# A change to a kernel

A Trainium2 kernel in Tile. Each change is traced through the code before it is run; then its result is given, and at the end why.

## The inputs

From the reference program:

~~~python
D_MODEL = 1024
BATCH = 1
SEQ = 1024
DEPTH = 1
DEC_BATCH = 8
DEC_SEQ = 1
PAST_LEN = 8192
PAGE_SIZE = 128
HEAD_DIM = 64
C_RWKV = 3 * D_MODEL // 8
C_HGRN = 3 * D_MODEL // 8
C_LRU = D_MODEL - C_RWKV - C_HGRN
D_MIX = C_RWKV + C_HGRN + C_LRU
RWKV_HEADS = C_RWKV // HEAD_DIM
HGRN_HEADS = C_HGRN // HEAD_DIM
HGRN_KDIM = 64
HGRN_FDIM = HGRN_HEADS * HGRN_KDIM
HGRN_CHUNK = 64
LRU_BLOCKS = 4
LRU_BLOCK = C_LRU // LRU_BLOCKS
CONV_WIDTH = 4
LRU_C = 8.0
W_LORA = 64
A_LORA = 64
G_LORA = 128
RWKV_COLS = 3 * C_RWKV + W_LORA + A_LORA + G_LORA
HGRN_COLS = 2 * HGRN_FDIM + 2 * C_HGRN
LRU_COLS = 2 * C_LRU
C_IN = RWKV_COLS + HGRN_COLS + LRU_COLS
D_FF = 4 * D_MODEL
NORM_EPS = 1e-6
GN_EPS = 64e-5
kernel_name = 'hybrid_rwkv7_hgrn2_rglru_decode_step'
F32 = jnp.float32
_first_inputs = setup_inputs
_narrow_inputs = setup_inputs
~~~

The reference program's inputs, by name, type and shape:

~~~text
x_prompt: float32 [1, 1024, 1024]
x_sample: float32 [8, 1, 1024]
state_wkv: float32 [1, 8, 6, 64, 64]
state_shift: float32 [1, 8, 1024]
state_hgrn: float32 [1, 8, 6, 64, 64]
state_lru: float32 [1, 8, 256]
state_conv: float32 [1, 8, 3, 256]
norm1_g: float32 [1, 1024]
w_in: float32 [1, 1024, 3456]
mu_shift: float32 [1, 1408]
rwkv_w0: float32 [1, 384]
rwkv_w_up: float32 [1, 64, 384]
rwkv_a0: float32 [1, 384]
rwkv_a_up: float32 [1, 64, 384]
rwkv_g_up: float32 [1, 128, 384]
rwkv_k_k: float32 [1, 384]
rwkv_k_a: float32 [1, 384]
rwkv_r_k: float32 [1, 6, 64]
rwkv_ln_w: float32 [1, 384]
rwkv_ln_b: float32 [1, 384]
hgrn_lb: float32 [1, 384]
hgrn_norm_g: float32 [1, 384]
lru_conv_w: float32 [1, 4, 256]
lru_conv_b: float32 [1, 256]
lru_wa: float32 [1, 4, 64, 64]
lru_ba: float32 [1, 256]
lru_wx: float32 [1, 4, 64, 64]
lru_bx: float32 [1, 256]
lru_lambda: float32 [1, 256]
w_out: float32 [1, 1024, 1024]
norm2_g: float32 [1, 1024]
mlp_w1: float32 [1, 1024, 4096]
mlp_w2: float32 [1, 4096, 1024]
final_g: float32 [1024]
~~~

## The kernel

This version passes the check below. Parts that the changes do not touch are left out, as marked.

~~~python
import math
from contextlib import ExitStack
import concourse.bass as bass
import concourse.tile as tile
from concourse import mybir
from concourse.masks import make_identity
from concourse._compat import with_exitstack
F32 = mybir.dt.float32
F32R = mybir.dt.float32r
I32 = mybir.dt.int32
AF = mybir.ActivationFunctionType
ALU = mybir.AluOpType
AX = mybir.AxisListType
PSUM = bass.MemoryType.PSUM
P = 128
D = 1024
KT = 8
T = 1024
NB = 8
TS = T + NB
TP = TS + NB
CH = ((0, 512), (512, 256), (768, 264))
HT = 512
HW = HT + NB
QT = 256
NQ = QT // 64
C = 64
NCK = HT // C
EPS = 1e-6
GN_EPS = 64e-5
DECAY = 0.5 * math.exp(-0.5)
FF = 4096
FB = 4
RPM, HPM = 6, 8
L_EV, L_OPS, D1, D2, D3, D4, D5, D6, D7, D8, D9, D10, D11, D12, D13, D14, D15, D16, D17, D18, D19, D20, D21, D22, D23, D24, D25, D26, D27, D28, D29, D30, D31, D32, D33, D34, D35, D36, D37, D38, D39, D40, D41, D42, L_N0, L_RB = 1.59, 2.88, 2, 10.6, 3.9, 1.6, 1.6, 1.6, 6.4, 1.6, 0.5, 1.6, 4.5, 2.08, 2.6, 1.6, 1.6, 1.4, 1.4, 3.04, 6, 1.6, 1.5, 3, 1.45, 2, 3, 0.8, 2, 2.6, 4, 4, 4, 1.6, 1.6, 6.31, 1.6, 3.3, 3, 0.99, 9.63, 1.6, 2.2, 1.1, 7.82, 0.54
N_WARM = 10
FIRST = tuple(f"in{col}_0" for col in (1152, 1280))
PRI = [-100, 0, 0, 300, 300, 300, 100, 300]
ORDER = [[(x[0], int(x[1])) for x in half.split()] for half in ("r0 w0 l0 h0 r1 l1 h1 r2 h2", "w0 r0 h0 r1 h1 l0 r2 h2 l1")]
NFB = FF // (FB * P)
COL_R, COL_K, COL_V, COL_WA, COL_G = 0, 384, 768, 1152, 1280
COL_HQ, COL_HF, COL_HI, COL_HG = 1408, 1792, 2176, 2560
COL_LX, COL_LG = 2944, 3200
@with_exitstack
def kernel_body(ctx: ExitStack, tc: tile.TileContext, i, o):
    nc = tc.nc
    V, S, G, PE = nc.vector, nc.scalar, nc.gpsimd, nc.tensor
    act = S.activation
    const = ctx.enter_context(tc.tile_pool(name="const", bufs=1))
    psum = ctx.enter_context(tc.tile_pool(name="psum", bufs=1, space=PSUM))
    wpool = ctx.enter_context(tc.tile_pool(name="wpool", bufs=2))
    PS_BUFS = {"big": 2, "ra": 2, "ch": 1, "o": 1, "h": 2}
    def ps(tag, name):
        return psum.tile([P, 512], F32, tag=tag, name=name, bufs=PS_BUFS[tag])
    now = [0.0]
    done = {}
    def mm(out, lhsT, rhs, start=True, stop=True):
        n, m = rhs.free_size(), lhsT.free_size()
        now[0] += n / 2400 if rhs.dtype == F32R else 0.19 if n < 16 else max(n, m) / (600 if m > 64 else 800)
        PE.matmul(out, lhsT, rhs, start=start, stop=stop)
    def tr(out, in_, idn):
        now[0] += 0.11
        PE.transpose(out, in_, idn)
    def ev(key, delay=1.5):
        done[key] = now[0] + delay
    def weave(streams, filler, to_the_end=False):
        live = [[g, 0.0, None, p] for g, p in zip(streams + [filler], PRI)]
        fill = live[-1]
        def ready(s):
            if s[2] is not None:
                if callable(s[2]):
                    if not s[2]():
                        return None
                    s[1], s[2] = now[0], None
                elif s[2] in done:
                    s[1], s[2] = max(s[1], done[s[2]]), None
                else:
                    return None
            return s[1]
        while live if to_the_end else len(live) > 1:
            r = [(ready(s), q, s) for q, s in enumerate(live)]
            r = [x for x in r if x[0] is not None]
            assert r, [s[2] for s in live]
            c = [x for x in r if x[2] is not fill and x[0] <= now[0]] or [x for x in r if x[2] is fill and x[0] <= now[0]]
            if not c:
                now[0] = min(x[0] for x in r)
                continue
            s = min(c)[2]
            try:
                with tc.high_priority(offset=s[3]):
                    w = next(s[0])
            except StopIteration:
                live.remove(s)
                continue
            if isinstance(w, (int, float)):
                s[1] = now[0] + w
            else:
                s[1], s[2] = now[0], w
    def bc(ap, shape):
        return ap.to_broadcast(shape)
    mhalf = const.tile([P, 32], F32, name="mhalf")
    G.memset(mhalf, -0.5)
    def rpow(ap):
        e = mhalf[0:ap.shape[0], 0:ap.free_size()]
        G.tensor_tensor(ap, ap, e if len(ap.shape) == 2 else e.rearrange("p (a b) -> p a b", b=ap.shape[2]), op=ALU.pow)
    mixp = ctx.enter_context(tc.tile_pool(name="mixp", bufs=1, side="right"))
    mix = [mixp.tile([P, TP], F32, name=f"mix{k}") for k in range(KT)]
    XC = ((0, HT), (HT, HT + 2 * NB))
    vt = const.tile([P, i["vecs"].shape[1]], F32, name="vt")
    nc.scalar.dma_start(vt, i["vecs"])
    def x_cols(k, hf):
        return mix[k][:, XC[hf][0]:XC[hf][0] + XC[hf][1]]
    def x_load(hf, ks=range(KT), place=lambda ins: ins):
        for k in ks:
            place(nc.sync.dma_start(x_cols(k, hf), i["xt"][k * P:(k + 1) * P, XC[hf][0]:XC[hf][0] + XC[hf][1]]))
    ident = const.tile([P, P], F32, name="ident")
    make_identity(nc, ident)
    bones = const.tile([P, P], F32, name="bones")
    G.memset(bones, 0.0)
    for h in range(2):
        G.memset(bones[h * 64:h * 64 + 64, h * 64:h * 64 + 64], 1.0)
    bones2 = bones.rearrange("p (h c) -> p h c", c=64)[:, :, 0]
    cmask = const.tile([P, 9, 64], F32, name="cmask")
    id64, smask, lmask = cmask[:, 0, :], cmask[:, 1:3, :], cmask[:, 3:9, :]
    rmask = const.tile([P, NQ, C], F32, name="rmask")
    G.memset(rmask, 1.0)
    G.memset(rmask[:, :, 0:1], 0.0)
    rmask_f = rmask.rearrange("p c t -> p (c t)")
    ones = const.tile([P, 1], F32, name="ones")
    V.memset(ones, 1.0)
    def lm(l, n):
        return bc(lmask[:, l, None, :].bitcast(I32), [P, n, 64])
    at = {}
    nrow = 0
    for name, n in zip((x for x, _ in VECS), (8, 11, 3, 3, 3, 3, 3, 3, 3, 3, 3, 8, 2, 2, 2, 2, 8)):
        at[name] = nrow
        nrow += n
    def vec(name, k, n=1):
        return vt[:, at[name] + k:at[name] + k + n]
    def derived(name, src, n, m, a):
        t = const.tile([P, n], F32, name=name)
        V.tensor_scalar(t, vec(src, 0, n), m, a, op0=ALU.mult, op1=ALU.add)
        return t
    omm = derived("omm", "mu", 11, -1.0, 1.0)
    hw0 = derived("hw0", "w0", 3, 0.5, 0.0)
    ha0 = derived("ha0", "a0", 3, 0.5, 0.0)
    hka = derived("hka", "ka", 3, 0.5, 0.0)
    omka = derived("omka", "ka", 3, -0.5, 1.0)
    hhg = derived("hhg", "hg", 3, 0.5, 0.0)
    hba = derived("hba", "ba", 2, 0.5, 0.0)
    hbx = derived("hbx", "bx", 2, 0.5, 0.0)
    lb = const.tile([P, 3], F32, name="lb")
    lb2 = const.tile([P, 3], F32, name="lb2")
    fA = const.tile([P, 3], F32, name="fA")
    fB = const.tile([P, 3], F32, name="fB")
    V.tensor_tensor(lb, vec("lb", 0, 3), vec("lb", 0, 3), op=ALU.subtract)
    act(lb, lb, AF.Exp)
    V.reciprocal(lb2, lb)
    V.tensor_tensor(lb, lb, lb2, op=ALU.mult)
    V.tensor_tensor(lb, lb, lb, op=ALU.subtract)
    V.tensor_scalar(fA, lb, -0.5, 0.5, op0=ALU.mult, op1=ALU.add)
    V.tensor_scalar(fB, lb, 0.5, 0.5, op0=ALU.mult, op1=ALU.add)
    nfA = const.tile([P, 3], F32, name="nfA")
    V.tensor_scalar(nfA, fA, -1.0, None, op0=ALU.mult)
    sp2 = const.tile([P, 2], F32, name="sp2")
    sp_e = const.tile([P, 2], F32, name="sp_e")
    sp_q = const.tile([P, 2], F32, name="sp_q")
    sp_s = const.tile([P, 2], F32, name="sp_s")
    V.tensor_scalar(sp_q, vec("lam", 0, 2), -1.0, None, op0=ALU.mult)
    V.tensor_tensor(sp_s, sp_q, vec("lam", 0, 2), op=ALU.max)
    act(sp_e, sp_s, AF.Exp, scale=-1.0)
    V.tensor_scalar(sp_s, sp_e, 2.0, None, op0=ALU.add)
    V.reciprocal(sp_s, sp_s)
    V.tensor_tensor(sp_e, sp_e, sp_s, op=ALU.mult)
    V.tensor_tensor(sp_s, sp_e, sp_e, op=ALU.mult)
    V.memset(sp2, 1.0 / 19.0)
    for n in range(17, 0, -2):
        V.tensor_tensor(sp2, sp2, sp_s, op=ALU.mult)
        V.tensor_scalar(sp2, sp2, 1.0 / n, None, op0=ALU.add)
    V.tensor_tensor(sp2, sp2, sp_e, op=ALU.mult)
    V.tensor_scalar(sp_q, sp_q, 0.0, 2.0, op0=ALU.max, op1=ALU.mult)
    V.scalar_tensor_tensor(sp2, sp2, 4.0, sp_q, op0=ALU.mult, op1=ALU.add)
    nsp2 = const.tile([P, 2], F32, name="nsp2")
    V.tensor_scalar(nsp2, sp2, -2.0, None, op0=ALU.mult)
    waup = const.tile([P, 384], F32, name="waup")
    gup = const.tile([P, 384], F32, name="gup")
    small = ctx.enter_context(tc.tile_pool(name="small", bufs=2))
    def inv_root(src, n, scale, eps, name):
        a = small.tile([P, 32], F32, tag="ir", name=f"ir_{name}", bufs=4)
        V.tensor_scalar(a[:, :n], src, scale, eps, op0=ALU.mult, op1=ALU.add)
        rpow(a[:, :n])
        return a
    def head_inv_root(sq, n, name, tag, floor, tmp):
        pc = ps(tag, f"pc_{name}")
        nt = n // P
        for t in range(nt):
            mm(pc[:, 2 * t:2 * t + 2], sq[:, t * P:(t + 1) * P], bones2)
        a = small.tile([P, 2 * nt], F32, tag="ir_kk", name=f"ir_{name}", bufs=1)
        V.tensor_scalar(a, pc[:, :2 * nt], floor, None, op0=ALU.max)
        rpow(a)
        V.tensor_copy(tmp.rearrange("p (x c) -> p x c", c=64), bc(a[:, :, None], [P, 2 * nt, 64]))
        yield D1
        pb = ps(tag, f"pb_{name}")
        for t in range(nt):
            tr(pb[:, t * P:(t + 1) * P], tmp[:, t * P:(t + 1) * P], ident)
        return pb[:, 0:n]
    def load_w(src, name, kt=KT, wpool=wpool, dst=None, parts=1):
        raw = wpool.tile([P, kt, P], F32, tag=f"raw{kt}", name=f"raw_{name}", bufs=2)
        wh, wl = dst or (wpool.tile([P, kt, P], F32R, tag=f"{q}{kt}", name=f"{q}_{name}", bufs=2) for q in ("wh", "wl"))
        for g in range(parts):
            ks = slice(g * kt // parts, (g + 1) * kt // parts)
            nc.sync.dma_start(raw[:, ks], src[:, ks])
            act(wh[:, ks], raw[:, ks], AF.Copy)
            if name in FIRST:
                V.tensor_tensor(wl[:, ks], raw[:, ks], wh[:, ks], op=ALU.subtract)
            else:
                act(wl[:, ks], wh[:, ks].bitcast(F32), AF.Copy, scale=-1.0)
                G.dma_start(wl[:, ks], src[:, ks], accum_op=ALU.add)
        return wh, wl
    def dense_steps(out, wh, wl, xh, xl, ks=range(KT), first=True, last=True):
        n = 0
        for k in ks:
            for a, b in ((wh, xh), (wh, xl), (wl, xh)):
                mm(out, a[:, k, :], b(k), start=first and n == 0, stop=last and n == 3 * len(ks) - 1)
                n += 1
                if n % 2 == 0:
                    yield 0.0
    def run(steps):
        for _ in steps:
            pass
    def dense(*args, **kw):
        run(dense_steps(*args, **kw))
    phase1 = ExitStack()
    xnp = ctx.enter_context(tc.tile_pool(name="xnp", bufs=1))
    rwp = phase1.enter_context(tc.tile_pool(name="rwp", bufs=1))
    phase0 = ExitStack()
    hgp = phase0.enter_context(tc.tile_pool(name="hgp", bufs=1, side="right"))
    xh, xl = [], []
    def warm(n):
        pt = ps("big", "warm")
        for _ in range(n):
            mm(pt[:, 0:P], ident, ident)
    def norm1(hf):
        n = HT + hf * NB
        pc = ps("h", f"xc{hf}")
        nt = 4 + hf
        a = small.tile([P, 8], F32, tag="ir_x", name=f"ir_x{hf}", bufs=1)
        G.memset(a, 1.0)
        for k in range(KT):
            x = x_cols(k, hf)[:, :n]
            tag = ("xc", "b", "att", "kh", "qe", "kt", "kq", "kq")[k] if hf == 0 else "kq" if k else "xc"
            sq = hgp.tile([P, HW if tag in ("xc", "kq") else HT], F32, tag=tag, name=f"xsq{hf}_{k}", bufs=2 if tag == "kq" else 1)[:, :n]
            if hf == 0 and k < 4:
                G.tensor_tensor(sq, x, x, op=ALU.mult)
            elif hf == 0:
# ... lines 256 to 263 left out
        for t in range(nt):
            w = min(P, n - t * P)
            mm(pc[0:w, t:t + 1], acc[:, t * P:t * P + w], ones)
        V.tensor_scalar(a[:, 0:4], pc[:, 0:4], 1.0 / D, EPS, op0=ALU.mult, op1=ALU.add)
# ... lines 268 to 272 left out
        for t in range(nt):
            w = min(P, n - t * P)
            mm(rbs[t // 4][:, t % 4 * P:t % 4 * P + w], bc(a[0:w, t:t + 1], [w, P]), ident[0:w, 0:w])
        if hf == 0:
# ... lines 277 to 279 left out
        rs = hgp.tile([P, HW], F32, tag="kq", name="xrb", bufs=2)
# ... lines 281 to 286 left out
    def xn_cols(hf):
        n = XC[hf][1]
        xh[:] = [xnp.tile([P, HT + 16], F32R, tag=f"xh{k}", name=f"xh{k}") for k in range(KT)]
        xl[:] = [xnp.tile([P, HT + 16], F32R, tag=f"xl{k}", name=f"xl{k}") for k in range(KT)]
        for k in range(KT):
            g = vec("g1", k) if hf == 0 else 1.0
            act(xh[k][:, :n], x_cols(k, hf), AF.Identity, scale=g)
            V.scalar_tensor_tensor(xl[k][:, :n], x_cols(k, hf), g, xh[k][:, :n].bitcast(F32), op0=ALU.mult, op1=ALU.subtract)
    def shift_out():
        sh = small.tile([P, KT, 1 + NB], F32, tag="sh", name="sh", bufs=1)
        for k in range(KT):
            G.tensor_copy(sh[:, k, :], mix[k][:, T - 1:TS])
        nc.gpsimd.dma_start(o["shift"], sh)
    HCH = (((0, 512),), ((0, 256), (256, 264)))
    free = {"pm": RPM, "hpm": HPM}
    def take(tag):
        yield lambda: free[tag] > 0
        free[tag] -= 1
    ahead = []
    def ask_w():
        if ahead:
            nxt = ahead[0]()
            ahead[0] = lambda: nxt
    def next_w(ask=True):
        w = ahead.pop(0)()
        if ask:
            ask_w()
        return w
    rb0 = mix[dict(r=0, h=3, l=6)[ORDER[0][-1][0]] + ORDER[0][-1][1]][:, 0:HT]
    early = {}
    def project(hf, col, c0, n, bank="big"):
        pt = ps(bank, f"in{col}_{hf}_{c0}")
        yield from dense_steps(pt[:, :n], *ws_[0], lambda k: xh[k][:, c0:c0 + n], lambda k: xl[k][:, c0:c0 + n])
        return pt[:, :n]
    def take_out(hf, out, pt):
        if hf == 0:
            V.tensor_tensor(out, pt, rb0, op=ALU.mult)
        else:
            S.copy(out, pt)
    ws_ = [None]
    def in_proj(hf, col, evac, shift=False):
        if (hf, col) not in early:
            ws_[0] = next_w()
        for c0, n in HCH[hf]:
            if shift and c0 + n == HW:
                n += NB
            pt = early.pop((hf, col), None)
            if pt is None:
                pt = yield from project(hf, col, c0, n)
            if hf == 0 and ("rb",) not in done:
                yield ("rb",)
            evac(pt, c0, n)
    bnd = const.tile([P, 11], F32, name="bnd")
    def shifted(hf, col, name, out, tag, bufs):
        k = col // P
        pr = rwp.tile([P, HT + 16], F32, tag="praw", name=f"praw_{name}", bufs=1)
        pm = rwp.tile([P, HW], F32, tag=tag, name=f"pm_{name}", bufs=bufs)
        def evac(pt, c0, n):
            take_out(hf, pr[:, c0:c0 + n], pt)
        yield from in_proj(hf, col, evac, shift=True)
# ... lines 347 to 357 left out
    sm = {nm: hgp.tile([P, 3, NB], F32, name=f"sm_{nm}") for nm in "rkv"}
    def rw_lora(_, hf):
        n = HT if hf == 0 else HW
        x = []
        yield from shifted(hf, COL_WA, f"wa{hf}", x, "xwa", 2)
        act(x[0][0:64, :n], x[0][0:64, :n], AF.Tanh)
        yield from shifted(hf, COL_G, f"xg{hf}", x, "xg", 2)
        act(x[1][:, :n], x[1][:, :n], AF.Tanh, scale=0.5)
        G.tensor_scalar(x[1][:, :n], x[1][:, :n], 0.5, 0.5, op0=ALU.mult, op1=ALU.add)
        lora[hf] = x
        ev(("lora", hf), 3.0)
    def rw_proj(j, hf):
        x = []
        for nm, col in (("r", COL_R), ("k", COL_K), ("v", COL_V)):
            yield from take("pm")
            yield from shifted(hf, col + j * P, f"{nm}{j}_{hf}", x, "pm", RPM)
            if hf == 1:
                G.tensor_copy(sm[nm][:, j, :], x[-1][:, HT:HW])
        rkv[j, hf] = x
        ev(("rkv", j, hf), 4.0)
    rw_state = [None, None, None]
    rw_st = [[rwp.tile([P, P], F32, name=f"st{j}_{q}") for q in range(2)] for j in range(3)]
# ... lines 380 to 384 left out
    PARTS = [(j, hf, qt) for hf in range(2) for j in range(3) for qt in range(2)]
    live = {}
    def w2(tag, n, bufs=2, name=None):
        return rwp.tile([P, QT], F32, tag=tag, name=f"{name or tag}_{n}", bufs=bufs)
    def units():
        for h in range(2):
            for c in range(NQ):
                yield c, h, brow[c % 2], slice(((c // 2) * 2 + h) * C, ((c // 2) * 2 + h) * C + C)
    def rw_operands(q):
        j, hf, qt = PARTS[q]
        n = f"{j}_{hf}_{qt}"
        q0 = qt * QT
# ... lines 397 to 402 left out
        def ck(ap):
            return ap.rearrange("p (c t) -> p c t", t=C)
# ... lines 405 to 424 left out
        ee = rwp.tile([P, NQ, C + 1], F32, tag="ee", name=f"ee_{n}", bufs=3)
        ar = rwp.tile([P, NQ, 2, C], F32, tag="ar", name=f"ar_{n}", bufs=3)
        kb = rwp.tile([P, NQ // 2, 4, C], F32, tag="kb", name=f"kb_{n}", bufs=1)
        kbt = rwp.tile([P, NQ, P], F32, tag="kbt", name=f"kbt_{n}", bufs=3)
        uv = rwp.tile([P, NQ, P], F32, tag="uv", name=f"uv_{n}", bufs=3)
# ... lines 430 to 464 left out
        live[q] = dict(ee=ee, ar=ar, kb=kb, kbt=kbt, uv=uv, bo=bo)
        ev(("A2", q), L_EV)
        yield D9
    def rw_inverse(q):
        j, hf, qt = PARTS[q]
        n = f"{j}_{hf}_{qt}"
        yield ("A2", q)
        ar, kb, uv = (live[q][x] for x in ("ar", "kb", "uv"))
        sc = rwp.tile([P, 2 * NQ, P], F32, tag="sc", name=f"sc_{n}", bufs=3)
# ... lines 474 to 477 left out
            pt = ps("ra", f"sc{h}_{n}")
# ... lines 479 to 495 left out
        for l in range(1, 6):
            last = l == 5
            wm = w2("wm", n, 2, f"wm{l}")
            wm3 = wm.rearrange("p (u t) -> p u t", t=C)
            pt = ps("ra", f"W{l}_{n}")[:, 0:QT]
            pt3 = pt.rearrange("p (u t) -> p u t", t=C)
            for c, h, b, cc in units():
                if last:
                    u, b0 = cc.start // C, b.start
                    mm(pt3[b0 + 32:b0 + 64, u, 0:32], sc[b0:b0 + 32, 2 * c + h, 32:64], xm[b0:b0 + 32, u, 0:32])
                else:
                    mm(pt[b, cc], sc[b, 2 * c + h, 0:64], xmf[b, cc])
            if last:
                for b0 in (0, 64):
                    S.copy(wm3[b0 + 32:b0 + 64, :, 0:32], pt3[b0 + 32:b0 + 64, :, 0:32])
# ... lines 511 to 513 left out
            pt = ps("ra", f"Y{l}_{n}")[:, 0:QT]
            pt3 = pt.rearrange("p (u t) -> p u t", t=C)
            for c, h, b, cc in units():
                if last:
                    u, b0 = cc.start // C, b.start
                    mm(pt3[b0:b0 + 32, u, 32:64], wm3[b0 + 32:b0 + 64, u, 0:32], ym[b0 + 32:b0 + 64, u, 32:64])
                else:
                    mm(pt[b, cc], wm[b, cc], ymf[b, cc])
            if last:
                for b0 in (0, 64):
                    V.tensor_copy(ym[b0:b0 + 32, :, 32:64], pt3[b0:b0 + 32, :, 32:64])
# ... lines 525 to 533 left out
        pt = ps("ra", f"mv_{n}")[:, 0:QT]
# ... lines 535 to 537 left out
        live[q].update(sc=sc, ym=ym, xm=xm)
        ev(("B", q), L_EV)
        yield D15
    def rw_chain(q):
        j, hf, qt = PARTS[q]
        n = f"{j}_{hf}_{qt}"
        yield ("B", q)
# ... lines 545 to 547 left out
        for c in range(NQ):
            st = rw_state[j]
            b = brow[c % 2]
            first = st is None
            mv = xm[b, (c // 2) * 2:(c // 2) * 2 + 2, :].rearrange("p h v -> p (h v)")
            if first:
                rh = mv
            else:
                mm(pt[b, 0:P], ar[:, c, 0, :], st)
                rht = rwp.tile([P, P], F32, tag="rh", name=f"rh{c}_{n}", bufs=1)
# ... lines 558 to 568 left out
            out = po[krow[c % 2], (c // 2) * P:(c // 2) * P + P]
            if not first:
                mm(out, ar[:, c, 1, :], st, stop=False)
            for h in range(2):
                hp = slice(h * 64, h * 64 + 64)
                mm(out[:, hp], sc[:, 2 * c + h, 64:128], uv[:, c, hp], start=first, stop=first or h == 1)
            wc = ee[:, c, C:C + 1]
            sn = rw_st[j][c % 2]
            if not first:
                ws = rwp.tile([P, P], F32, tag="ws", name=f"ws{c}_{n}", bufs=2)
# ... lines 579 to 586 left out
            if c == NQ - 1:
# ... lines 588 to 590 left out
                sums = small.tile([P, 2, NQ], F32, tag="gs", name=f"gs_{n}", bufs=2)
# ... lines 592 to 595 left out
            yield D18
        if hf == 1 and qt == 1:
            nc.gpsimd.dma_start(o["p_wkv"][j], rw_state[j])
    def rw_finish(q):
        j, hf, qt = PARTS[q]
        n = f"{j}_{hf}_{qt}"
        yield ("C", q)
# ... lines 603 to 605 left out
        sq = small.tile([P, 64], F32, tag="gsq", name=f"gsq_{n}", bufs=1)
# ... lines 607 to 626 left out
    def rw_sample_lora():
        tcol = slice(HT, HW)
        xwa, sg = lora[1]
        out = hgp.tile([P, 3, 3, NB], F32, name="s_lora")
        for q, (w, x) in enumerate(((waup[0:64], xwa[0:64]), (waup[64:128], xwa[64:128]), (gup, sg))):
            pl = ps("h", f"s_lora{q}")
            for j in range(3):
                mm(pl[:, j * NB:(j + 1) * NB], w[:, j * P:(j + 1) * P], x[:, tcol])
            V.tensor_copy(out[:, q], pl[:, 0:24].rearrange("p (j b) -> p j b", b=NB))
        return out
    def rw_sample(j, lora):
        yield ("rkv", j, 1)
        def t1(name):
            return hgp.tile([P, NB], F32, tag=f"s_{name}", name=f"s_{name}{j}")
        def sv(name):
            return vec(name, j)
        B3 = [P, NB, 64]
        st = hgp.tile(B3, F32, tag="kh", name=f"s_st{j}", bufs=1)
        tm = hgp.tile(B3, F32, tag="qe", name=f"s_tm{j}", bufs=1)
        dg = hgp.tile(B3, F32, tag="kt", name=f"s_dg{j}", bufs=1)
# ... lines 647 to 669 left out
        def cols(x):
            return bc(x[:, :, None], B3)
        def sums(x, name):
            pd = ps("h", f"rows_{name}{j}")
            mm(pd, bones, x.rearrange("p b v -> p (b v)"))
            return pd.rearrange("p (b v) -> p b v", v=64)
# ... lines 676 to 709 left out
    def hp_tile(name):
        return hgp.tile([P, HW + 3], F32, tag="hpm", name=name, bufs=HPM)
# ... lines 712 to 718 left out
                def evac_f(pt, c0, n):
                    x = t[:, c0:c0 + n]
                    if hf == 0:
                        take_out(hf, x, pt)
                    act(x, pt if hf else x, AF.Tanh, scale=0.5)
                yield from in_proj(hf, COL_HF + j * P, evac_f)
            elif w == "g":
                def evac_g(pt, c0, n):
                    if hf == 0:
                        take_out(hf, pt, pt)
                    act(t[:, c0:c0 + n], pt, AF.Tanh, scale=0.5)
                    V.scalar_tensor_tensor(t[:, c0:c0 + n], t[:, c0:c0 + n], 1.0, pt, op0=ALU.add, op1=ALU.mult)
# ... lines 731 to 737 left out
    rqs = [hgp.tile([P, 2, HT // 2], F32, name=f"rq{q}") for q in range(2)]
# ... lines 739 to 741 left out
    def hg_run(j, hf):
        yield ("hg", j, hf)
        th, q, iv, gs = hgin[j, hf]
        lf = hgp.tile([P, HW], F32, tag="kq", name=f"lf{j}_{hf}", bufs=2)[:, 0:HT]
        A, B = fA[:, j:j + 1], fB[:, j:j + 1]
# ... lines 747 to 749 left out
        if hf == 1:
            fs = small.tile([P, NB], F32, tag="hfs", name=f"hfs{j}")
# ... lines 752 to 759 left out
    def hg_finish(j, om, x, gsv):
        V.scalar_tensor_tensor(om, x, hhg[:, j:j + 1], gsv, op0=ALU.mult, op1=ALU.mult)
    def hg_half(j, hf, lf, kin, q, iv, gs):
# ... lines 763 to 766 left out
        b = pool.tile([P, NCK, C], F32, tag="b", name=f"b_{n}", bufs=1)
# ... lines 768 to 770 left out
        att = pool.tile([P, 2, NCK // 2, C], F32, tag="att", name=f"att_{n}", bufs=1)
        A4 = [P, 2, NCK // 2, C]
        def scaled(l):
            hh = 1 << l
            kq = pool.tile([P, HW], F32, tag="kq", name=f"kq{l}_{n}", bufs=2)[:, 0:HT]
# ... lines 776 to 790 left out
        def gram(l, kq, rq):
            hh = 1 << l
            pt = ps("h", f"gram{l}_{n}")[:, 0:4 * C]
            pt4 = pt.rearrange("p (h c t) -> p h c t", h=2, t=C // 2)
            for c in range(NCK):
                op_ = slice((c % 2) * 64, (c % 2) * 64 + 64)
                mm(pt4[op_, :, c // 2, :], kq[:, c * C:(c + 1) * C], rq[:, :, c * C // 2:(c + 1) * C // 2])
            V.copy_predicated(att.rearrange("p h c (m r j) -> p (h c) m r j", r=2, j=hh)[:, :, :, 1, :],
                              bc(lmask[:, l, :].rearrange("p (m r j) -> p m r j", r=2, j=hh)[:, None, :, 1, :].bitcast(I32),
                                 [P, NCK, C // (2 * hh), hh]),
                              pt.rearrange("p (x m j) -> p x m j", x=NCK, j=hh))
        vt_ = pool.tile([P, 4, P], F32, tag="vt", name=f"vt_{n}", bufs=1)
# ... lines 803 to 806 left out
        qk = pool.tile([P, HT], F32, tag="kh", name=f"qk_{n}", bufs=1)
# ... lines 808 to 822 left out
        wl_ = pool.tile([P, NCK], F32, tag="wl", name=f"wl_{n}", bufs=1)
        act(wl_, b[:, :, C - 1], AF.Exp)
        kh = pool.tile([P, NCK, C], F32, tag="kh", name=f"kh_{n}", bufs=1)
# ... lines 826 to 829 left out
        qe = pool.tile([P, NCK, C], F32, tag="qe", name=f"qe_{n}", bufs=1)
# ... lines 831 to 839 left out
        kt = pool.tile([P, 4, P], F32, tag="kt", name=f"kt_{n}", bufs=1)
# ... lines 841 to 850 left out
        ad = pool.tile([P, 2, 4 * C], F32, tag="kh", name=f"ad_{n}", bufs=1)
# ... lines 852 to 854 left out
        for c in range(NCK):
            st = hg_state[j]
            pc = ad[:, c % 2, (c // 2) * C:(c // 2 + 1) * C]
            sn = pool.tile([P, C], F32, tag="hst", name=f"hst{c}_{n}", bufs=10)
            if st is None:
                V.tensor_copy(sn, pc)
            else:
# ... lines 862 to 866 left out
        for c in range(NCK):
            pp = slice((c % 2) * 64, (c % 2) * 64 + 64)
            for h in range(2):
                out = po[pp, (c // 2) * P + h * 64:(c // 2) * P + h * 64 + 64]
                mm(out, att[pp, h, c // 2, :], vt_[pp, c // 2, h * 64:h * 64 + 64], start=c < 2 and h == 0, stop=c > 5 and h == 1 and sts[c] is None)
        for c in range(NCK):
            pp = slice((c % 2) * 64, (c % 2) * 64 + 64)
            for h in range(2):
                out = po[pp, (c // 2) * P + h * 64:(c // 2) * P + h * 64 + 64]
                if sts[c] is not None:
                    mm(out, qp[c // 4][:, h, c % 4 * C:c % 4 * C + C], sts[c], start=False, stop=c > 5 and h == 1)
        sums = small.tile([P, NCK], F32, tag="hs", name=f"hs_{n}", bufs=2)
        ot = pool.tile([P, HT], F32, tag="qe", name=f"hot_{n}", bufs=1)
# ... lines 880 to 887 left out
        for c in range(4):
            tr(pt[:, c * P:(c + 1) * P], ot[:, c * P:(c + 1) * P], ident)
        hg_finish(j, mix[3 + j][:, cs], pt, gs[:, 0:HT])
        yield D35
    def hg_sample(j, fs, kin, q, iv, gs):
        pool = hgp
        B3 = [P, NB, 64]
        st = pool.tile(B3, F32, tag="kh", name=f"hsst{j}", bufs=1)
        nc.gpsimd.dma_start(st, i["hgrn"][j])
        dg = pool.tile(B3, F32, tag="kt", name=f"hsdg{j}", bufs=1)
        G.tensor_tensor(dg, bc(id64[:, None, :], B3), bc(iv[:, :, None], B3), op=ALU.mult)
        G.tensor_tensor(st, st, bc(fs[:, :, None], B3), op=ALU.mult)
        yield D36
        pd = ps("h", f"hsrow{j}")
        mm(pd, bones, dg.rearrange("p b k -> p (b k)"))
        V.tensor_tensor(dg, pd.rearrange("p (b k) -> p b k", k=64), bc(kin[:, :, None], B3), op=ALU.mult)
        G.tensor_tensor(st, st, dg, op=ALU.add)
        nc.gpsimd.dma_start(o["s_hgrn"][j], st)
        yield D37
        po = ps("h", f"hso{j}")
        for b in range(NB):
            for h in range(2):
                hp = slice(h * 64, h * 64 + 64)
                mm(po[hp, b:b + 1], st[hp, b, :], q[hp, b:b + 1])
        om = mix[3 + j][:, T:TS]
        V.tensor_copy(om, po[:, 0:NB])
        sq = small.tile([P, NB], F32, tag="hssq", name=f"hssq{j}")
        V.tensor_tensor(sq, om, om, op=ALU.mult)
        yield D38
        pq = ps("h", f"hsq{j}")
        mm(pq[:, 0:NB], bones, sq)
        ir = inv_root(pq[:, 0:NB], NB, 1.0 / 64.0, EPS, f"hs{j}")
        V.tensor_tensor(om, om, ir[:, 0:NB], op=ALU.mult)
        hg_finish(j, om, om, gs)
    lcar = const.tile([P, 2, 4], F32, name="lcar")
    G.memset(lcar, 0.0)
    def lru_proj(t, hf):
        if hf == 1:
            yield ("LRU", t, 0)
        x = []
        for w in ("xb", "gl", "gq"):
            yield from take("hpm")
            x.append(hp_tile(f"l{w}{t}_{hf}"))
        xb, gl, gq = x
        G.tensor_copy(xb[:, 0:3], lcar[:, t, 0:3])
        yield from in_proj(hf, COL_LX + t * P, lambda pt, c0, n: take_out(hf, xb[:, 3 + c0:3 + c0 + n], pt))
        def evac_g(pt, c0, n):
            take_out(hf, gl[:, c0:c0 + n], pt)
            act(gq[:, c0:c0 + n], gl[:, c0:c0 + n], AF.Square)
        yield from in_proj(hf, COL_LG + t * P, evac_g)
        lruin[t, hf] = x
        ev(("lru", t, hf), 1.5)
    def lru(t, hf):
        yield ("lru", t, hf)
        xb, gl, gq = lruin[t, hf]
        n = HT if hf == 0 else HW
        s0 = hf * HT
        def f(ap):
            return ap[:, 0:n]
        V.tensor_scalar(f(gq), f(gq), 0.044715, 1.0, op0=ALU.mult, op1=ALU.add)
        V.tensor_tensor(f(gq), f(gq), f(gl), op=ALU.mult)
        act(f(gq), f(gq), AF.Tanh, scale=math.sqrt(2.0 / math.pi))
        V.scalar_tensor_tensor(f(gl), f(gq), 1.0, f(gl), op0=ALU.add, op1=ALU.mult)
        def cw(j):
            return vec("cw", 2 * j + t)
        xc = hgp.tile([P, HW], F32, tag="xc", name=f"lxc{t}_{hf}", bufs=1)
        V.tensor_scalar(f(xc), xb[:, 3:3 + n], cw(3), vec("cb", t), op0=ALU.mult, op1=ALU.add)
        cv = cst[:, t, 0:24].rearrange("p (b j) -> p b j", j=3)
        for j in range(3):
            V.scalar_tensor_tensor(xc[:, 0:HT], xb[:, j:j + HT], cw(j), xc[:, 0:HT], op0=ALU.mult, op1=ALU.add)
            if hf == 1:
                V.scalar_tensor_tensor(xc[:, HT:HW], cv[:, :, j], cw(j), xc[:, HT:HW], op0=ALU.mult, op1=ALU.add)
        if hf == 0:
            V.tensor_copy(lcar[:, t, 0:3], xb[:, HT:HT + 3])
        else:
            so = small.tile([P, 36], F32, tag="lso", name=f"lso{t}", bufs=1)
            V.tensor_copy(so[:, 9:12], xb[:, HT:HT + 3])
            sv = so[:, 12:36].rearrange("p (b j) -> p b j", j=3)
            V.tensor_copy(sv[:, :, 0:2], cv[:, :, 1:3])
            V.tensor_copy(sv[:, :, 2], xb[:, 3 + HT:3 + HW])
        rt, it = xb, gq
        yield D39
        for g, (dst, bias) in enumerate(((rt, hba), (it, hbx))):
            for c0, w in (((0, 512),) if hf == 0 else ((0, 260), (260, 260))):
                pt = ps("o", f"lg{t}_{g}_{hf}_{c0}")
                mm(pt[:, 0:w], lruw[:, 2 * g + t, :], xc[:, c0:c0 + w])
                act(dst[:, c0:c0 + w], pt[:, 0:w], AF.Tanh, bias=bias[:, t:t + 1], scale=0.5)
                yield D40
        V.scalar_tensor_tensor(f(xc), f(it), 1.0, f(xc), op0=ALU.add, op1=ALU.mult)
        m = gq
        act(f(m), f(rt), AF.Exp, bias=nsp2[:, t:t + 1], scale=nsp2[:, t:t + 1])
        act(f(rt), f(rt), AF.Tanh, bias=sp2[:, t:t + 1], scale=sp2[:, t:t + 1])
        V.scalar_tensor_tensor(f(m), f(m), 1.0, f(rt), op0=ALU.add, op1=ALU.mult)
        V.tensor_scalar(f(rt), f(m), -1.0, 1.0, op0=ALU.mult, op1=ALU.add)
        V.scalar_tensor_tensor(f(m), f(rt), 1.0, f(m), op0=ALU.add, op1=ALU.mult)
        V.tensor_scalar(f(m), f(m), 1e-12, None, op0=ALU.max)
        act(f(m), f(m), AF.Sqrt)
        V.scalar_tensor_tensor(f(m), f(m), 0.5, f(xc), op0=ALU.mult, op1=ALU.mult)
        hs = xc
        V.tensor_tensor_scan(hs[:, 0:HT], rt[:, 0:HT], m[:, 0:HT], 0.0 if hf == 0 else lcar[:, t, 3:4], op0=ALU.mult, op1=ALU.add)
        if hf == 1:
            V.tensor_tensor(hs[:, HT:HW], rt[:, HT:HW], cst[:, t, 24:32], op=ALU.mult)
            V.tensor_tensor(hs[:, HT:HW], hs[:, HT:HW], m[:, HT:HW], op=ALU.add)
        V.scalar_tensor_tensor(mix[6 + t][:, s0:s0 + n], f(gl), 0.5, f(hs), op0=ALU.mult, op1=ALU.mult)
        free["hpm"] += 3
        ev(("LRU", t, hf), 14.0)
        if hf == 0:
            V.tensor_copy(lcar[:, t, 3:4], hs[:, HT - 1:HT])
            return
        V.tensor_copy(so[:, 0:9], hs[:, HT - 1:HW])
        nc.gpsimd.dma_start(o["lru"][t], so)
    x2 = mix
    OCH = (CH[0:1], CH[1:3])
    acc = {}
    KS = (0, 1, 3, 4, 6, 7, 2, 5)
    def mixed(k, hf):
        if k < 3:
            return [("P", 6 * hf + 2 * k + 1)] + [("HG", k, 1)] * hf
        return [("HG", k - 3, hf) if k < 6 else ("LRU", k - 6, hf)]
    def out_proj(hf):
        s0, n = hf * HT, HT if hf == 0 else HW
        mh = [xnp.tile([P, HT + 16], F32R, tag=f"xh{k}", name=f"mh{k}") for k in range(KT)]
        ml = [xnp.tile([P, HT + 16], F32R, tag=f"xl{k}", name=f"ml{k}") for k in range(KT)]
        def split(ks):
            for k in ks:
                for key in mixed(k, hf):
                    yield key
                act(mh[k][:, :n], mix[k][:, s0:s0 + n], AF.Copy)
                V.tensor_tensor(ml[k][:, :n], mix[k][:, s0:s0 + n], mh[k][:, :n].bitcast(F32), op=ALU.subtract)
        def evac(m, c0, cn, pt, xt):
            xm = x2[m][:, c0:c0 + cn]
            V.tensor_tensor(xm, pt[:, :cn], xt, op=ALU.add)
            a = acc[c0][:, :cn]
            if m == 0:
                act(a, xm, AF.Square)
            else:
                sq = rwp.tile([P, HW], F32, tag="pm", name=f"sq{m}_{c0}", bufs=RPM)
                act(sq[:, :cn], xm, AF.Square)
                V.tensor_tensor(a, a, sq[:, :cn], op=ALU.add)
            if m == KT - 1:
                ev(("acc", c0), 2.5)
        def load(m):
            ws[m] = next_w(m + 1 < lead or m >= lead)
            xts[m] = rwp.tile([P, HW], F32, tag="pm", name=f"xr{m}_{hf}", bufs=RPM)
            nc.gpsimd.dma_start(xts[m][:, :n], i["xt"][m * P:(m + 1) * P, s0:s0 + n])
        yield from split(KS[:6])
        lead = 1 + hf
        ws, pts = {}, {}
        def part(m, ks):
            for c0, cn in OCH[hf]:
                if ks[0] == KS[0]:
                    pts[m, c0] = ps("ra" if m == 1 and lead == 2 else "big", f"out{m}_{c0}")
                lc = slice(c0 - s0, c0 - s0 + cn)
                yield from dense_steps(pts[m, c0][:, :cn], *ws[m], lambda k: mh[k][:, lc], lambda k: ml[k][:, lc], ks,
                                       first=ks[0] == KS[0], last=ks[-1] == KS[-1])
                if ks[-1] == KS[-1]:
                    evac(m, c0, cn, pts[m, c0], xts[m][:, lc])
        xts = {}
        for m in range(lead):
            load(m)
            yield from part(m, KS[:6])
        yield from split(KS[6:])
        if hf == 1:
            yield ("end",)
        for m in range(KT):
            if m >= lead:
                load(m)
            yield from part(m, KS[6:] if m < lead else KS)
            if m < lead:
                ask_w()
    def norm2(c0, n, tmp):
        yield ("acc", c0)
        pc = ps("ch", f"nc_{c0}")
        nt = (n + P - 1) // P
        a = small.tile([P, 8], F32, tag="ir_n", name=f"ir_n{c0}", bufs=3)
        G.memset(a, 1.0)
        for t in range(nt):
            w = min(P, n - t * P)
            mm(pc[0:w, t:t + 1], acc[c0][:, t * P:t * P + w], ones)
        V.tensor_scalar(a[:, 0:n // P], pc[:, 0:n // P], 1.0 / D, EPS, op0=ALU.mult, op1=ALU.add)
        if n % P:
            V.tensor_scalar(a[0:n % P, nt - 1:nt], pc[0:n % P, nt - 1:nt], 1.0 / D, EPS, op0=ALU.mult, op1=ALU.add)
        rpow(a[:, 0:nt])
        yield D41
        rb = ps("h" if c0 == 768 else "o", f"nb_{c0}")
        for t0 in range(0, n, P):
            w = min(P, n - t0)
            mm(rb[:, t0:t0 + w], bc(a[0:w, t0 // P:t0 // P + 1], [w, P]), ident[0:w, 0:w])
        for k in range(KT):
            tt = tmp(f"tt{k}_{c0}")
            h, l = nhl(k, c0, n)
            V.scalar_tensor_tensor(tt[:, :n], x2[k][:, c0:c0 + n], vec("g2", k), rb[:, :n], op0=ALU.mult, op1=ALU.mult)
            act(h, tt[:, :n], AF.Copy)
            E = V if k % 2 else G
            E.tensor_tensor(l, tt[:, :n], h.bitcast(F32), op=ALU.subtract)
            yield D42
        ev(("nh", c0), 3.0)
    lruw = const.tile([P, 4, P], F32, name="lruw")
    G.memset(lruw, 0.0)
    cst = const.tile([P, 2, 32], F32, name="lcst")
    def cols(group, j):
        return [c + j * P for c in dict(w=(COL_WA, COL_G), r=(COL_R, COL_K, COL_V), h=(COL_HF, COL_HQ, COL_HI, COL_HG),
                                        l=(COL_LX, COL_LG))[group]]
    def projections():
        for col, bank in zip((col for group, j in ORDER[0] for col in cols(group, j)), ("big", "big", "o")):
            ws_[0] = next_w()
            early[0, col] = yield from project(0, col, 0, HT, bank)
        for hf in range(2):
            for group, j in ORDER[hf]:
                yield from dict(w=rw_lora, r=rw_proj, h=hg_proj, l=lru_proj)[group](j, hf)
                if (group, hf) == ("w", 0):
                    x_load(1, place=tc.keep_in_program_order)
                    ev(("x", 1), 8.0)
                    for dst, name in ((cmask, "masks"), (waup, "waup"), (gup, "gup"), (cst, "lcst")):
                        nc.sync.dma_start(dst, i[name])
                    for h in range(2):
                        nc.sync.dma_start(lruw[h * 64:h * 64 + 64, :, h * 64:h * 64 + 64], i["lruw"][h])
            if hf == 0:
                xn_cols(1)
                shift_out()
        acc[0] = rwp.tile([P, HT + 16], F32, tag="praw", name="acc0", bufs=1)
        yield from out_proj(0)
        yield from middle()
    def each(f, *args):
        for a in args:
            yield from f(*a)
    def hgrn():
        yield from norm1(0)
        yield ("x", 1)
        yield from norm1(1)
        for hf in range(2):
            if hf == 1:
                yield ("lora", 1)
                s_lora = rw_sample_lora()
            for j in range(3):
                if hf == 1:
                    yield from rw_sample(j, s_lora)
                yield from hg_run(j, hf)
    NP = [(q,) for q in range(len(PARTS))]
    def start():
        ahead.extend((lambda col=col, hf=hf: load_w(i["w_in"][col // P], f"in{col}_{hf}", parts=2 if not hf and col == COL_WA else 1))
                     for hf in range(2) for group, j in ORDER[hf] for col in cols(group, j))
        ahead.extend((lambda m=m, hf=hf: load_w(i["w_out"][m], f"out{m}_{hf}")) for hf in range(2) for m in range(KT))
        ahead.extend((lambda f=f: load_w(i["w1"][f], f"w1_{f}")) for f in range(2))
        with tc.high_priority(offset=2000):
            ask_w()
            x_load(0)
            xn_cols(0)
        warm(N_WARM)
    later = []
    def nhl(k, c0, n):
        if c0 == 0:
            return nh0[k], nl0[k]
        if not later:
            later.extend([xnp.tile([P, HT + 16], F32R, tag=f"{t}{q}", name=f"n{t}{q}") for q in range(KT)] for t in ("xh", "xl"))
        return (later[q][k][:, c0 - HT:c0 - HT + n] for q in range(2))
    mlps = []
    def middle():
        yield from out_proj(1)
        phase1.close()
        mlps.append(ctx.enter_context(tc.tile_pool(name="mlp", bufs=1, reuse_waits="tile")))
        mlp = mlps[0]
        mlps.append(mlp.tile([P, D], F32, name="fg"))
        nc.gpsimd.dma_start(mlps[1], i["final_g"].partition_broadcast(P))
        us = [up_tile(*next_w()) for f in range(2)]
        for c in CH:
            for f in range(2):
                yield ("nh", c[0])
                yield from up_chunk(f, us[f], *c)
        mlps.append(us)
    def up_tile(wh, wl):
        return [mlps[0].tile([P, TS], F32R, tag=t, name=t, bufs=5) for t in ("hh", "hl")] + [wh, wl]
    def up_chunk(f, u, c0, n):
        hh, hl, wh, wl = u
        pt = ps("big", f"up{f}_{c0}")
        yield from dense_steps(pt[:, :n], wh, wl, lambda k: nhl_(k, c0, n)[0], lambda k: nhl_(k, c0, n)[1])
        rl = mlps[0].tile([P, 512], F32, tag="rl", name=f"rl{f}_{c0}", bufs=2)
        act(rl[:, :n], pt[:, :n], AF.Relu)
        V.scalar_tensor_tensor(rl[:, :n], pt[:, :n], 0.0, rl[:, :n], op0=ALU.max, op1=ALU.mult)
        act(hh[:, c0:c0 + n], rl[:, :n], AF.Copy)
        V.tensor_tensor(hl[:, c0:c0 + n], rl[:, :n], hh[:, c0:c0 + n].bitcast(F32), op=ALU.subtract)
    def nhl_(k, c0, n):
        return tuple(nhl(k, c0, n))
    def norms():
        yield from norm2(*CH[0], lambda nm: rwp.tile([P, HW], F32, tag="pm", name=nm, bufs=RPM))
        for c in CH[1:]:
            yield from norm2(*c, lambda nm: mlps[0].tile([P, 512], F32, tag="wl4", name=nm, bufs=2))
    with tc.manual_schedule(engines={mybir.EngineType.PE}):
        start()
        dense_work = projections()
        weave([each(rw_chain, *NP), each(rw_inverse, *NP[0::2]), each(rw_inverse, *NP[1::2]), each(rw_operands, *NP), each(rw_finish, *NP), hgrn(),
               each(lru, *((t, hf) for hf in range(2) for t in range(2)))], dense_work)
        done["end",] = now[0]
        phase0.close()
        nhp = ctx.enter_context(tc.tile_pool(name="nhp", bufs=1, side="right", reuse_waits="tile"))
        nh0, nl0 = ([nhp.tile([P, HT], F32R, name=f"{q}0_{k}") for k in range(KT)] for q in ("nh", "nl"))
        for c0, n in CH[1:]:
            acc[c0] = nhp.tile([P, 264], F32, name=f"acc{c0}")
        weave([norms()], dense_work, to_the_end=True)
    mlp, fg, first = mlps
    def whole(f):
        u = up_tile(*load_w(i["w1"][f], f"w1_{f}"))
        for c in CH:
            run(up_chunk(f, u, *c))
        return u[:2]
    def final_banks(t):
        if t == 8:
            return [ps("ch", f"fin{t}_0"), ps("o", f"fin{t}_1")]
        return [ps("ra" if t % 2 else "h", f"fin{t}_{g}") for g in range(2)]
    def final_rows(t, m, pts):
        n = P if t < 8 else NB
        tr(pts[m // 4][0:n, m % 4 * P:(m % 4 + 1) * P], x2[m][:, t * P:t * P + n], ident)
    def final_tiles(t):
        ss = small.tile([P, 2], F32, tag="fss", name=f"fss{t}", bufs=3)
        if t == 8:
            return ss, [mlp.tile([P, 512], F32, tag="rl", name=f"yt{t}", bufs=2) for g in range(2)]
        yt = mlp.tile([P, D], F32, tag="yt", name=f"yt{t}", bufs=2)
        return ss, [yt[:, g * 512:(g + 1) * 512] for g in range(2)]
    def final_squares(t, g, pts, ss, yt):
        n = P if t < 8 else NB
        act(yt[g][0:n], pts[g][0:n, :], AF.Square, scale=1.0 / 32.0, accum_out=ss[0:n, g:g + 1])
    def final(t, pts, ss, yt):
# ... lines 1210 to 1213 left out
        for g in range(2):
            gc = slice(g * 512, (g + 1) * 512)
            if t in (7, 8) and g == 1:
                act(yt[g][0:n], pts[g][0:n, :], AF.Identity, scale=ss[0:n, 0:1])
                G.tensor_tensor(yt[g][0:n], yt[g][0:n], fg[0:n, gc], op=ALU.mult)
# ... lines 1219 to 1221 left out
    def down(b, m, wh, wl, cols):
        for c0, n in cols:
            pt = ps("big", f"dn{b}_{m}_{c0}")
            dense(pt[:, :n], wh, wl, lambda k: hid[k][0][:, c0:c0 + n], lambda k: hid[k][1][:, c0:c0 + n], range(FB))
            V.tensor_tensor(x2[m][:, c0:c0 + n], x2[m][:, c0:c0 + n], pt[:, :n], op=ALU.add)
    def w_down(b, m):
        return i["w2"][b, m]
# ... lines 1229 to 1236 left out
    for m in range(KT):
        if m < 6:
            w = wpool.tile([P, 2, FB, P], F32R, tag=("raw8", "wh8", "wl8")[m % 3], name=f"w2_{m}", bufs=2)
# ... lines 1240 to 1242 left out
    for c0, n in CH:
        tiles = range(c0 // P, (c0 + n + P - 1) // P)
        beside = len(tiles) < 4
        fin = {t: (final_banks(t), *final_tiles(t)) for t in tiles} if beside else {}
        for m in range(KT):
# ... lines 1248 to 1252 left out
        for t in tiles:
            if not beside:
                fin[t] = (final_banks(t), *final_tiles(t))
                for m in range(KT):
# ... lines 1257 to 1260 left out
VECS = (("g1", "norm1_g"), ("mu", "mu_shift"), ("w0", "rwkv_w0"), ("a0", "rwkv_a0"), ("kk", "rwkv_k_k"), ("ka", "rwkv_k_a"),
        ("rk", "rwkv_r_k"), ("lnw", "rwkv_ln_w"), ("lnb", "rwkv_ln_b"), ("lb", "hgrn_lb"), ("hg", "hgrn_norm_g"),
        ("cw", "lru_conv_w"), ("cb", "lru_conv_b"), ("ba", "lru_ba"), ("bx", "lru_bx"), ("lam", "lru_lambda"), ("g2", "norm2_g"))
_OUTS = [("y_prompt", (T, D)), ("y_sample", (NB, D)), ("shift", (P, KT, 1 + NB)), ("p_wkv", (3, P, P)), ("p_hgrn", (3, P, 64)),
         ("lru", (2, P, 36)), ("s_wkv", (3, P, NB, 64)), ("s_hgrn", (3, P, NB, 64))]
def column_tiles(np, w, rows):
    r, c = w.shape
    return w.reshape(r // rows, rows // P, P, c // P, P).transpose(0, 3, 2, 1, 4)
def lay_out(np, a):
    def heads(x):
        return x.reshape(NB, 3, 2, 64, 64).transpose(1, 2, 3, 0, 4).reshape(3, P, NB, 64)
# ... lines 1272 to 1286 left out
def outputs(np, r):
    def heads(x):
        return x.reshape(3, 2, 64, NB, 64).transpose(3, 0, 1, 2, 4).reshape(1, NB, 6, 64, 64)
    sh = r["shift"].transpose(2, 1, 0).reshape(1 + NB, D)
    wkv = r["p_wkv"].reshape(3, 2, 64, 2, 64)
    wkv = np.stack([wkv[:, h, :, h] for h in range(2)], axis=1).reshape(1, 1, 6, 64, 64)
    lru = r["lru"].reshape(256, 36)
    out = (r["y_prompt"][None], r["y_sample"][:, None], wkv.swapaxes(3, 4), sh[None, None, 0], r["p_hgrn"].reshape(1, 1, 6, 64, 64),
           lru[:, 0][None, None], lru[:, 9:12].T[None, None], heads(r["s_wkv"]).swapaxes(3, 4), sh[None, 1:], heads(r["s_hgrn"]),
           lru[:, 1:9].T[None], lru[:, 12:].reshape(256, NB, 3).transpose(1, 2, 0)[None])
    return tuple(np.ascontiguousarray(x) for x in out)
def build(arrays):
    import concourse.bacc as bacc
    nc = bacc.Bacc("TRN2", target_bir_lowering=False, num_devices=1, dynamic_dma_scratch_size=2048)
    i = {n: nc.dram_tensor(f"in_{n}", x.shape, mybir.dt.from_np(x.dtype), kind="ExternalInput").ap() for n, x in arrays.items()}
    o = {n: nc.dram_tensor(f"out_{n}", shape, F32, kind="ExternalOutput").ap() for n, shape in _OUTS}
    with tile.TileContext(nc, schedule_with_timeline_sim=True) as tc:
        kernel_body(tc, i, o)
    return nc
def kernel(**inputs):
    import numpy as np
    from concourse.bass_utils import run_bass_kernel_spmd
    arrays = {n: np.ascontiguousarray(x) for n, x in lay_out(np, {n: np.asarray(x) for n, x in inputs.items()}).items()}
    nc = build(arrays)
    r = run_bass_kernel_spmd(nc, [{f"in_{n}": x for n, x in arrays.items()}], core_ids=[0]).results[0]
    return outputs(np, {n: r[f"out_{n}"] for n, _ in _OUTS})
~~~

## The check

Each version is built for the chip and then run in the instruction-level simulator with its race detector on. The run must end, and the outputs must be finite and agree with the reference within bounds. A version can fail by a data race, a semaphore race, a deadlock, NaN or inf, wrong values, a read of memory that it has not written, or a refusal by the build. The simulator fills memory that was never written with NaN and refuses most reads of bytes that still belong to an earlier tile. Tile gives a tile its slot at its first write; tiles of one tag take their slots in the order in which the code first writes them, while other ready work may be reordered; a deadlock over slots is found when the kernel is built.

## Change 1, to the kernel above

~~~diff
--- before.py
+++ after.py
@@ -34,6 +34,7 @@
 RPM, HPM = 6, 8
 L_EV, L_OPS, D1, D2, D3, D4, D5, D6, D7, D8, D9, D10, D11, D12, D13, D14, D15, D16, D17, D18, D19, D20, D21, D22, D23, D24, D25, D26, D27, D28, D29, D30, D31, D32, D33, D34, D35, D36, D37, D38, D39, D40, D41, D42, L_N0, L_RB = 1.59, 2.88, 2, 10.6, 3.9, 1.6, 1.6, 1.6, 6.4, 1.6, 0.5, 1.6, 4.5, 2.08, 2.6, 1.6, 1.6, 1.4, 1.4, 3.04, 6, 1.6, 1.5, 3, 1.45, 2, 3, 0.8, 2, 2.6, 4, 4, 4, 1.6, 1.6, 6.31, 1.6, 3.3, 3, 0.99, 9.63, 1.6, 2.2, 1.1, 7.82, 0.54
 N_WARM = 10
+HOLD = 1.2
 FIRST = tuple(f"in{col}_0" for col in (1152, 1280))
 PRI = [-100, 0, 0, 300, 300, 300, 100, 300]
 ORDER = [[(x[0], int(x[1])) for x in half.split()] for half in ("r0 w0 l0 h0 r1 l1 h1 r2 h2", "w0 r0 h0 r1 h1 l0 r2 h2 l1")]
@@ -66,6 +67,7 @@
     def weave(streams, filler, to_the_end=False):
         live = [[g, 0.0, None, p] for g, p in zip(streams + [filler], PRI)]
         fill = live[-1]
+        last = fill
         def ready(s):
             if s[2] is not None:
                 if callable(s[2]):
@@ -85,7 +87,9 @@
             if not c:
                 now[0] = min(x[0] for x in r)
                 continue
-            s = min(c)[2]
+            if last is fill and len(c) == 1 and c[0][2] is not fill and now[0] - c[0][0] < HOLD:
+                c = [x for x in r if x[2] is fill and x[0] <= now[0]] or c
+            s = last = min(c)[2]
             try:
                 with tc.high_priority(offset=s[3]):
                     w = next(s[0])
@@ -1045,6 +1049,8 @@
         xts = {}
         for m in range(lead):
             load(m)
+            if m == 1:
+                yield ("B", len(PARTS) - 1)
             yield from part(m, KS[:6])
         yield from split(KS[6:])
         if hf == 1:
~~~

### Trace

1. Hunks in order.
   - `HOLD = 1.2`, a new constant.
   - `last = fill`, initial value per `weave` call.
   - The choice in `weave`: a lone ready stream may be passed over for the filler while its lateness is under 1.2. This alters the TensorE emission order only.
   - `out_proj`: `if m == 1: yield ("B", len(PARTS) - 1)` between `load(1)` and `part(1, KS[:6])`. Touched: `ra` (two banks), `big`, tag `pm`, the raw8/wh8/wl8 slots.

2. Can the new choice loop without progress, or fail in Python? `r` holds `(time, q, s)`, and the filler's entry qualifies only if its time is at most `now[0]`. Otherwise `or c` restores the stream. Each pass that reaches the new choice calls `next` on something. `q` is unique, so `min(c)` never compares the lists. After the filler ends, no entry of `r` is `fill`, and `or c` again applies. No spin arises.

3. First trips by hand. `last` is `fill`; a stream became ready at 10.0 and now is 10.4. The slack 0.4 is below 1.2, so the filler emits two matmuls of `dense_steps`: 512/2400 each, so now is 10.83. It may go again until the slack reaches 1.2, near 11.25, and then the stream runs and `last` becomes that stream. With two streams ready `len(c) == 1` is false and the old order holds. A stream therefore slips by roughly one to two units of modelled time, never without end.

4. Does the new wait name a real key? `PARTS` has 2·3·2 = 12 entries, so the key is `("B", 11)`. `each(rw_inverse, *NP[1::2])` ends with q = 11 and executes `ev(("B", q), L_EV)`. For hf = 0 `lead` is 1 and m is only 0, so the wait occurs once, with hf = 1 and `lead` 2.

5. Could the filler waiting there starve that inverse? Both halves of `projections` come before `out_proj(0)`, so every `rkv`, `lora`, `hg` and `lru` event is set by then. The remaining streams depend on one another only, and `assert r` keeps finding a live one. No cycle comes from the key.

6. Do the buffers held during the wait block the streams? `load(0)` and `load(1)` stood before the same matmuls already. `xr0_1` and `xr1_1` take `pm` slots. `pm` has six slots, whose latest holders are r, k, v of j = 1 and j = 2, hf = 1. `split(KS[:6])` waited for `("P", 9)`, the end of j = 1, so the next two slots belong to finished parts. out0 and out1 fill the two raw8/wh8/wl8 slots, and `load(1)` asks for no third. out0 holds both `big` banks to the end, and no printed stream takes `big` at this stage. That closes.

7. Now `ra`. `ps("ra" if m == 1 and lead == 2 else "big", ...)` takes two tiles for c0 = 512 and 768, and they stay open past `yield ("end",)`. Any inverse matmul into `ra` emitted after them would wait for a slot that is released only after `end`, while TensorE keeps its order: a deadlock. The new wait emits these after all of inverse 11. The suspicion that HOLD lets the filler overtake inverse 11 is closed by the yield.

8. Inverse 10 belongs to the other stream. Does B 11 imply B 10? Not by a printed line. `("P", 9)` implies parts 8 and 9 are through chain and finish, so the streams stand at 10 and 11. `rw_operands` runs as one `each`, so `("A2", 10)` precedes `("A2", 11)` by a whole operand part, and both inverses run the same steps. When both are ready the earlier time goes first. Inverse 10 should end first, with a margin much larger than HOLD; this is timing, not proof.

9. Other order-dependent slots: `kb` has bufs=1, and operands 11 may touch it before inverse 10's reads are emitted; the waits there (lines 397 to 424) are left out. The banks of `rw_chain`'s `pt` and `po` (lines 545 to 547) are left out too. The early `big`, `big`, `o` projections are consumed after `("rb",)`, before the filler writes further banks, so HOLD does not reorder those.

10. Data: no operand or shape in the code changes, and Tile still derives the semaphores from the accesses. `out1` still starts with `first=ks[0] == KS[0]` in its own bank, and the Trainium skill's PSUM page gives an open accumulation group a zero region of one bank, which no live tile shares. Races and values are unaffected.

11. Weighing: the riskiest access is out1's first write to both `ra` banks. `yield ("B", len(PARTS) - 1)` closes it for part 11, and the order of operands nearly closes it for part 10. The remaining risk is a build deadlock from shifted TensorE order. The forecast is a pass, with deadlock as the alternative.

Verdict before the run: it passes the check (chance of passing: 76 in 100).

### Result

The version passed the check. It also gave the right result on a Trainium2 chip.

## Why change 1 passed

A near version deadlocked:

~~~text
DeadlockException: Deadlock detected!
Tile wh_out2_1_8855 (needed by I-8858, InstActivation from kernel.py::217) is waiting for a slot of tag 'wh8' of pool 'wpool' (bufs=2); all of that tag's slots are held by wh_out0_1_8258, wh_out1_1_8366.
Tile raw_out4_1_8961 (needed by I-8964, InstDMACopy from kernel.py::216) is waiting for a slot of tag 'raw8' of pool 'wpool' (bufs=2); all of that tag's slots are held by raw_out2_1_8854, raw_out3_1_8881.
Tile Y2_2_1_1_8558 (needed by I-8559, InstMatmult from kernel.py::61) is waiting for a slot of tag 'ra' of pool 'psum' (bufs=2); all of that tag's slots are held by out1_512_8497, out1_768_8530.
[cut]
~~~

From that version to this one:

~~~diff
--- before.py
+++ after.py
@@ -1050,4 +1050,6 @@
         for m in range(lead):
             load(m)
+            if m == 1:
+                yield ("B", len(PARTS) - 1)
             yield from part(m, KS[:6])
         yield from split(KS[6:])
~~~

The likeliest break was `ps("ra" if m == 1 and lead == 2 else "big", ...)`. In `out_proj(1)` it takes two `ra` banks, for chunks 512 and 768, and `PS_BUFS` gives `ra` only two. Both sums stay open past `yield ("end",)`, which is set only when every other stream has finished.

`yield ("B", len(PARTS) - 1)` keeps this right: key 11 is set at the end of `rw_inverse(11)`, so out1's matmuls are emitted after that inverse's own.

The near version lacks only this yield. Its message has `Y2_2_1_1_8558`, the l = 2 step of part j = 2, hf = 1, qt = 1, which is q = 11, waiting for `ra` held by `out1_512_8497` and `out1_768_8530`. The cycle: out1's remaining matmuls are emitted after `yield ("end",)`, so they stand after Y2 in the manually scheduled TensorE order and the banks are never freed. The `wh8` and `raw8` waits likely follow, since out0 and out1 cannot finish either.

The deciding rule, that a slot frees only after its tile's last access while TensorE order is fixed, comes from the code and the message. Part 10 has no such wait; stream timing placed it (not pinned by a printed line).

The trace in hindsight. The forecast was right, and step 7 decided it by the real cause. Step 6 is false in one place: "whose latest holders are r, k, v of j = 1 and j = 2, hf = 1". `out_proj(0)` runs after those projections and takes 15 more `pm` tiles, eight `xr{m}_0` and seven `sq{m}_0`, so the next two slots come from those tiles and not, as the step infers, from "finished parts". Its conclusion still holds: both loads stood before the same matmuls already. Step 1's "alters the TensorE emission order only" is too narrow: `next(s[0])` emits a stream's instructions for every engine, first writes of shared tags included, and only TensorE is under `tc.manual_schedule`.

Steps 8 and 9 rested on timing and on left-out lines. The pass settles inverse 10, `kb` and the chain's banks for this build only; another `HOLD` is not run. The chip run gave the right result too. No second fault was named.

To carry over. When a change to emission order, with TensorE order fixed, lets a filler open accumulation banks that take every slot of their tag and that it keeps until other streams end, check that those streams' own uses of that tag are emitted first, by an explicit wait rather than by timing.
